# A change to a kernel

A Trainium2 kernel in Tile. Each change is traced through the code before it is run; then its result is given, and at the end why.

## The inputs

From the reference program:

~~~python
D_MODEL = 1024
BATCH = 1
SEQ = 1024
DEPTH = 2
CTX_LEN = 256
GRID_W = 64
EPS = 1e-6
MIN_FORGET = 1e-20
D_MIX = D_MODEL
HG_HEADS = 4
HG_DIM = 64
HG_WIDTH = HG_HEADS * HG_DIM
HG_CHUNK = 64
MLA_HEADS = 6
MLA_NOPE = 64
MLA_ROPE = 32
MLA_V = 64
MLA_Q_RANK = 256
MLA_KV_RANK = 128
MLA_WIDTH = MLA_HEADS * MLA_V
NA_HEADS = 6
NA_DIM = 64
NA_WIDTH = NA_HEADS * NA_DIM
NA_WIN_R = 8
NA_WIN_C = 16
HG_IN = 5 * HG_WIDTH
MLA_IN = MLA_Q_RANK + MLA_KV_RANK + MLA_ROPE
NA_IN = 3 * NA_WIDTH
D_IN = HG_IN + MLA_IN + NA_IN
ROPE_BASE = 10000.0
Q_BLOCK = 128
N_EXPERTS = 16
EC_CAPACITY = 2
F_EXPERT = 1024
kernel_name = 'hybrid_hgrn2_mla_natten_ec_dit'
_drawn_inputs = setup_inputs
def setup_inputs(seed: int = 0) -> dict:
    key = jax.random.key(seed)
    ks = jax.random.split(key, 22)
    def nrm(k, shape, scale):
        return jax.random.normal(k, shape, jnp.float32) * scale
    return {
        'x': nrm(ks[0], (BATCH, SEQ, D_MODEL), 1.0),
        'c': nrm(ks[1], (BATCH, D_MODEL), 1.0),
        'ctx': nrm(ks[2], (BATCH, CTX_LEN, D_MODEL), 1.0),
        'c_ctx': nrm(ks[3], (D_MODEL,), 1.0),
        'ada_w': nrm(ks[4], (DEPTH, D_MODEL, 6 * D_MODEL), 0.5 * D_MODEL ** -0.5),
        'ada_b': nrm(ks[5], (DEPTH, 6 * D_MODEL), 0.02),
        'norm_mix_g': 1.0 + nrm(ks[6], (DEPTH, D_MODEL), 0.02),
        'norm_ffn_g': 1.0 + nrm(ks[7], (DEPTH, D_MODEL), 0.02),
        'w_in': nrm(ks[8], (DEPTH, D_MODEL, D_IN), D_MODEL ** -0.5),
        'hgrn_lb_logits': nrm(ks[9], (2, DEPTH, HG_WIDTH), 0.1),
        'hgrn_onorm_g': 1.0 + nrm(ks[10], (DEPTH, HG_DIM), 0.02),
        'mla_qnorm_g': 1.0 + nrm(ks[11], (DEPTH, MLA_Q_RANK), 0.02),
        'mla_w_uq': nrm(ks[12], (DEPTH, MLA_Q_RANK, MLA_HEADS * (MLA_NOPE + MLA_ROPE)), MLA_Q_RANK ** -0.5),
        'mla_kvnorm_g': 1.0 + nrm(ks[13], (DEPTH, MLA_KV_RANK), 0.02),
        'mla_w_ukv': nrm(ks[14], (DEPTH, MLA_KV_RANK, MLA_HEADS * (MLA_NOPE + MLA_V)), MLA_KV_RANK ** -0.5),
        'na_rpb': nrm(ks[15], (DEPTH, NA_HEADS, 2 * NA_WIN_R - 1, 2 * NA_WIN_C - 1), 0.1),
        'w_out': nrm(ks[16], (DEPTH, D_MIX, D_MODEL), D_MIX ** -0.5),
        'router_w': nrm(ks[17], (DEPTH, D_MODEL, N_EXPERTS), D_MODEL ** -0.5),
        'exp_w1': nrm(ks[18], (DEPTH, N_EXPERTS, D_MODEL, F_EXPERT), D_MODEL ** -0.5),
        'exp_w3': nrm(ks[19], (DEPTH, N_EXPERTS, D_MODEL, F_EXPERT), D_MODEL ** -0.5),
        'exp_w2': nrm(ks[20], (DEPTH, N_EXPERTS, F_EXPERT, D_MODEL), F_EXPERT ** -0.5),
        'final_norm_g': 1.0 + nrm(ks[21], (D_MODEL,), 0.02),
    }
def setup_inputs(seed=0):
    import zlib
    import numpy as np
    out = dict(_drawn_inputs(seed))
    spreads = {}
    factors = {'ada_b': 2.783,
     'norm_mix_g': 7.059,
     'norm_ffn_g': 5.713,
     'hgrn_lb_logits': 6.769,
     'hgrn_onorm_g': 8.0,
     'mla_qnorm_g': 8.0,
     'mla_kvnorm_g': 8.0,
     'na_rpb': 8.0,
     'final_norm_g': 2.746}
    for name, (base, spread) in spreads.items():
        noise = np.random.default_rng([zlib.crc32(name.encode()), seed]).standard_normal(out[name].shape)
        drawn = base * np.exp(spread * noise) if base else spread * noise
        out[name] = __import__('jax').numpy.asarray(drawn.astype(out[name].dtype))
    for name, factor in factors.items():
        out[name] = (out[name] * factor).astype(out[name].dtype)
    return out
~~~

## The kernel

This version passes the check below. Parts that the changes do not touch are left out, as marked.

~~~python
import numpy as np
from contextlib import ExitStack
import concourse.bass as bass
import concourse.tile as tile
from concourse import mybir
F32 = mybir.dt.float32
F32R = mybir.dt.float32r
BF16 = mybir.dt.bfloat16
I32 = mybir.dt.int32
U32 = mybir.dt.uint32
AF = mybir.ActivationFunctionType
OP = mybir.AluOpType
# ... lines 13 to 18 left out
NT = 10
# ... lines 20 to 121 left out
class Net:
# ... lines 123 to 174 left out
    def layer(self, l):
# ... lines 176 to 178 left out
        self.nq = NT if self.wc else 8
        self.A, self.SH, self.GF = self.mods[l]
        with ExitStack() as es:
# ... lines 182 to 186 left out
            nqt = self.nq * 128
# ... lines 188 to 282 left out
    def gate_rows(self, pool, n, r, name, g=None):
# ... lines 284 to 287 left out
        for h in range(2):
# ... lines 289 to 291 left out
            nc.vector.tensor_copy(sel, self.ident[:, row:row + 1].to_broadcast([128, 128]))
# ... lines 293 to 378 left out
    def project(self, es):
        nc, l, I = self.nc, self.l, self.I
        hp = es.enter_context(self.pool("hT", side="right"))
        wc, nq = self.wc, self.nq
        nqt = nq * 128
# ... lines 384 to 444 left out
        self.nav = self.dr.tile([NT, 128, 384], F32, name=f"nav{l}")
# ... lines 446 to 485 left out
        self.hv = self.dr.tile([NT, 128, 256], F32, name=f"hv{l}")
        self.gd = self.dr.tile([2, 128, nqt], F32, name=f"hgate{l}")
        if l > 0:
# ... lines 489 to 492 left out
            nc.vector.tensor_tensor(lb, lb, mx[:, :, :, None].to_broadcast([128, 2, 2, DEPTH]), op=OP.subtract)
# ... lines 494 to 496 left out
            nc.vector.tensor_tensor(lb, lb, mx[:, :, :, None].to_broadcast([128, 2, 2, DEPTH]), op=OP.mult)
# ... lines 498 to 520 left out
        tokens(256, 256, [(t, 0, emit) for t in range(NT)])
# ... lines 522 to 526 left out
        tokens(2464, 384, [(t, 0, emit_v) for t in range(NT)])
# ... lines 528 to 535 left out
        lg = lp.tile([128, 3], F32, name="lg")
        nc.sync.dma_start(lg[:, 0:2], I["qg"][l])
        nc.sync.dma_start(lg[:, 2:3], I["kg"][l])
        def hv(a):
            return a.rearrange("p (h x k) -> p h x k", h=2, x=2)
        def emit_c(t, ps):
# ... lines 542 to 570 left out
            for j in range(4):
                if j < 2 and t >= nq:
# ... lines 573 to 578 left out
                if j < 3:
                    nc.scalar.mul(s[:, :n], pt[:, :n], lg[:, j:j + 1])
# ... lines 581 to 584 left out
        tokens(1280, 416, [(t, 0 if t < nq else 256, emit_c) for t in range(NT)])
# ... lines 586 to 608 left out
    def hgrn(self, fill):
        nc, l, I = self.nc, self.l, self.I
        hg = self.hg_es.enter_context(self.pool("hg", bufs=1))
        self.St = hg.tile([128, NT, 2, 2, 128], F32, name="St")
        for hh in range(2):
            nc.gpsimd.memset(self.St.rearrange("p t c d e -> p (t c d) e")[64 * hh:64 * hh + 64, :, 64 - 64 * hh:128 - 64 * hh], 0.0)
        self.Ttot = hg.tile([128, 2, 2, NT], F32, name="Ttot")
        self.hA = self.dr.tile([NT, 128, 512], F32, name=f"hA{l}")
        self.hF = [self.dr.tile([2, 128, self.nq * 128], F32, name=f"hF{l}{d}") for d in range(2)]
# ... lines 618 to 651 left out
    def hgrn_out(self, fill):
        nc, l, I = self.nc, self.l, self.I
        St, Ttot = self.St, self.Ttot
        self.mixHd = self.dr.tile([2, 128, self.nq * 128], F32, name=f"mixH{l}")
        order = ([8, 9] + list(range(8)), [9, 8] + list(range(7, -1, -1)))
        before = {(d, cur): (o[n - 1] if n else None) for d, o in enumerate(order) for n, cur in enumerate(o)}
        with ExitStack() as es:
# ... lines 659 to 674 left out
            for t in range(NT):
                chain(0, order[0][t])
                chain(1, order[1][t])
            for t0, nt in [(4, 4), (0, 4)] + ([(8, 2)] if self.wc else []):
# ... lines 679 to 687 left out
                for c in range(2):
# ... lines 689 to 709 left out
                    nc.scalar.copy(rb[:, :2 * nt], sd[:, :2 * nt, None].to_broadcast([128, 2 * nt, 64]))
# ... lines 711 to 722 left out
    def hgrn_group(self, wk, w, t0, nt, masks):
# ... lines 724 to 726 left out
        withq = t0 < self.nq
# ... lines 728 to 784 left out
        for lev in range(HGRN_LEVELS):
# ... lines 786 to 792 left out
            if withq:
# ... lines 794 to 801 left out
                if lev < 5:
                    nc.vector.copy_predicated(
                        A[:, :nt * 128].rearrange("p (a i) -> p a i", i=32),
                        masks[:, lev][:, None, :].to_broadcast([128, nt * 4, 32]),
# ... lines 806 to 810 left out
            for d in range(2):
                od, ev = (1, 0) if d == 0 else (0, 1)
                sh = [128, 2, nb, h]
                if withq:
                    a = blk(F[d])[:, :, :, od]
                    nc.vector.tensor_tensor(a, a, tots[d][:, :, :, ev, None].to_broadcast(sh), op=OP.mult)
                a = blk(K[d])[:, :, :, ev]
                nc.gpsimd.tensor_tensor(a, a, tots[d][:, :, :, od, None].to_broadcast(sh), op=OP.mult)
# ... lines 819 to 907 left out
    def values(self, pr):
# ... lines 909 to 914 left out
        nc.vector.tensor_copy(rb, rr[:, :, None].to_broadcast([128, 2, 64]))
# ... lines 916 to 930 left out
    def na(self):
        nc, l, I = self.nc, self.l, self.I
        nq = self.nq
        with ExitStack() as es:
# ... lines 935 to 939 left out
            V = one.tile([128, NT, 384], F32, name="naV")
            prep = {}
            def prepare(c, rnd=nc.gpsimd.tensor_copy):
                sp = prep[c] = {}
                def load():
                    for nm, src, n in (("q", self.naq, nq * 128), ("k", self.nak, 1280)):
# ... lines 946 to 967 left out
                for b in (0, 2, 1):
                    t0, n = TOKB[b]
                    for hh in range(2):
                        for nm, lim in (("k", 1280), ("q", nq * 128)):
# ... lines 972 to 974 left out
            def unit(c, t, hh, pr):
# ... lines 976 to 1011 left out
                def exp():
                    if hh == 0:
                        pr["sums"] = self.sm.tile([128, 2], F32, name="sums")
                    P = st["P"] = wk.tile([128, 832], F32, name="P", tag="P", bufs=2)
# ... lines 1016 to 1024 left out
            for c in range(3):
                for t in range(nq):
# ... lines 1027 to 1044 left out
            per = 2 * nq
            for c in range(3):
                slot = [None] * per
                if c < 2:
                    for i, f in enumerate(pre[c]):
                        slot[per - 1 - len(pre[c]) + i if i else 0] = f
                bg += slot
# ... lines 1052 to 1057 left out
    def mla_loads(self, p):
        nc, l, I = self.nc, self.l, self.I
        nqt = self.nq * 128
# ... lines 1061 to 1070 left out
    def mla(self, pre):
        nc, l, I = self.nc, self.l, self.I
        nq = self.nq
        nqt = nq * 128
# ... lines 1075 to 1077 left out
        with ExitStack() as es:
            pr_ = es.enter_context(self.pool("mla_p", side="right"))
            V = pr_.tile([128, NT, 384], F32, name="mV")
# ... lines 1081 to 1135 left out
            def scores(b, j):
# ... lines 1137 to 1139 left out
                for hh in range(2):
# ... lines 1141 to 1146 left out
                    P = wk.tile([128, 512], F32, name="P", tag="P", bufs=10)
# ... lines 1148 to 1163 left out
            def end(b, part):
                nt = b.n // 128
                if part == 0:
# ... lines 1167 to 1173 left out
                    nc.scalar.copy(b.rb[:, :2 * nt], r[:, :2 * nt, None].to_broadcast([128, 2 * nt, 64]))
# ... lines 1175 to 1183 left out
            blocks = [Block(c, *q) for c in range(3) for q in cuts[c][:1] + ((TOKB[2],) if nq == NT else ()) + cuts[c][1:]]
# ... lines 1185 to 1263 left out
    def mla_project(self, es, qd, kd, V):
        nc, l, I = self.nc, self.l, self.I
        nq = self.nq
        nqt = nq * 128
# ... lines 1268 to 1302 left out
        qblocks = blocks if nq == NT else blocks[:2]
# ... lines 1304 to 1309 left out
                        s = src[b][k][:, t0:t0 + n] if nkc > 1 else src[b][:, t0:t0 + n]
                        self.mm(ps[:m, :n], W[a][:, k, c0:c0 + m], s, i == 0, i == 3 * nkc - 1)
                        i += 1
                emit(ps[:m, :n], slice(t0, t0 + n))
        def stage():
            return wk.tile([128, 512], F32, name="mst", tag="mst", bufs=4)
        def rope(i, c0, m):
            hold = {}
            def put(s, ts):
                n = ts.stop - ts.start
                nc.scalar.dma_start(qd[1][4 * i:4 * i + m // 32, :, ts].rearrange("h d n -> (h d) n"), s[:m, :n])
            def emit_a(ps, ts):
                s = stage()
                n = ts.stop - ts.start
                if ts.start < 1024:
                    nc.vector.tensor_tensor(s[:m, :n], ps, cosC[:m, ts], op=OP.mult)
                    hold[ts.start] = s
                else:
                    nc.scalar.mul(s[:m, :n], ps, SC)
                    put(s, ts)
            def emit_b(ps, ts):
                tmp = wk.tile([128, 512], F32, name="ropet", tag="ropet", bufs=2)
                nc.vector.tensor_tensor(tmp[:m], ps, sinC[:m, ts], op=OP.mult)
                s = hold[ts.start]
                nc.gpsimd.tensor_tensor(s[:m], s[:m], tmp[:m], op=OP.add)
                put(s, ts)
            up(ws["uq"], c0, m, cH, qblocks, 2, emit_a)
            up(ws["uq"], c0 + m, m, cH, blocks[:2], 2, emit_b)
        def nope(c, q, k):
            def emit_q(ps, ts):
                s = stage()
                n = ts.stop - ts.start
                nc.scalar.mul(s[:, :n], ps, SC)
                nc.scalar.dma_start(qd[0][2 * c:2 * c + 2, :, ts].rearrange("h d n -> (h d) n"), s[:, :n])
            def emit_k(ps, ts):
                s = stage()
                n = ts.stop - ts.start
                nc.vector.tensor_copy(s[:, :n], ps)
                nc.sync.dma_start(kd[2 * c:2 * c + 2, :, ts].rearrange("h d n -> (h d) n"), s[:, :n])
            if k:
                up(ws["ukv"], 128 * c, 128, vH, blocks, 1, emit_k)
            if q:
                up(ws["uq"], 128 * c, 128, cH, qblocks, 2, emit_q)
        yield stage()
        nope(0, False, True)
        rope(0, 384, 128)
        nope(0, True, False)
        yield
        nope(1, False, True)
        rope(1, 640, 64)
        yield
        nope(1, True, False)
        nope(2, True, True)
        yield
        for t in range(NT):
            ps = self.one()
            ts = slice(t * 128, t * 128 + 128)
            for m, (a, b) in enumerate(((0, 0), (0, 1), (1, 0))):
                self.mm(ps[:, :384], vH[b][:, ts], ws["ukv"][a][:, 0, 384:768], m == 0, m == 2)
            nc.scalar.copy(V[:, t], ps[:, :384])
            yield
    def w_out(self, es):
        nc, l, I = self.nc, self.l, self.I
        nq = self.nq
        self.rp = es.enter_context(self.pool("route"))
        rp = self.rp
        self.xd[l] = (self.dr.tile([L, D], F32, name=f"xd{l}"), self.dr.tile([NCTX, D], F32, name=f"xc{l}"))
        self.xn = (self.dr.tile([L, D], F32, name=f"xn{l}"), self.dr.tile([NCTX, D], F32, name=f"xnc{l}"))
        aff = rp.tile([128, NT, 16], F32, name="aff")
        self.aff = aff
        self.posT = rp.tile([128, NT, 16], F32, name="posT")
        self.aux = rp.tile([128, NT, 16, 5], BF16, name="aux")
        cst = {}
        for n, sh, dt in (("esame", [128, 128], F32), ("eless", [128, 128], F32), ("quarter", [128, 1], F32),
                          ("cbits", [128, 24], F32), ("cstep", [128, 24], F32), ("tokid", [128, 10, 2], F32)):
            cst[n] = rp.tile(sh, dt, name=n)
            nc.sync.dma_start(cst[n], I[n])
        cst["slot"] = rp.tile([128, 2, 128], BF16, name="slot")
        cst["esameR"] = rp.tile([128, 128], F32R, name="esameR")
        nc.vector.tensor_copy(cst["esameR"], cst["esame"])
# ... lines 1390 to 1396 stand in the diff
            ww = e2.enter_context(self.pool("wos"))
            wk = e2.enter_context(self.pool("wok", bufs=2))
            for k in range(len(self.WH), 8):
                self.wo_load(ww, k, f"woH{k}", f"woL{k}")
            WH, WL = self.WH, self.WL
            rw = gp.tile([128, 8, 16], F32, name="rw")
            nc.sync.dma_start(rw, I["rw"][l])
            iota = gp.tile([128, 2, 128], F32, name="iota")
            nc.sync.dma_start(iota, I["iota"])
            nc.vector.tensor_copy(cst["slot"], iota)
            esum = gp.tile([128, 16], F32, name="esum")
            nc.sync.dma_start(esum, I["esum"])
            gA = {}
            rA, rS = {}, {}
            def router(r):
                rA[r] = gp.tile([128, 8, 32], F32, name=f"rA{r}")
                nc.gpsimd.memset(rA[r][:, :, 16:], 0.0)
                rS[r] = gp.tile([128, 16], F32, name=f"rS{r}")
                tmp = gp.tile([128, 8, 16], F32, name="rtmp", tag="rtmp")
                ones = gp.tile([128, 128], F32, name="ones", tag="ones")
                nc.gpsimd.memset(ones, 1.0)
                sh = [128, 8, 16]
                nc.gpsimd.tensor_tensor(rA[r][:, :, :16], rw, self.A[:, 1, r, :, None].to_broadcast(sh), op=OP.mult)
                nc.gpsimd.tensor_tensor(tmp, rw, self.SH[:, 1, r, :, None].to_broadcast(sh), op=OP.mult)
                ps = self.one()
                for k in range(8):
                    self.mm(ps[:, :16], ones, tmp[:, k], k == 0, k == 7)
                nc.vector.tensor_copy(rS[r], ps[:, :16])
            order = ([8, 9] if self.wc else []) + list(range(8))
            for t in order:
                r = 0 if t < 8 else 1
                rows = slice(t * 128, t * 128 + 128) if t < 8 else slice((t - 8) * 128, (t - 7) * 128)
                mH = wk.tile([128, 8, 128], F32R, name="mH", tag="mH")
                mL = wk.tile([128, 8, 128], F32R, name="mL", tag="mL")
                for m, c in ((self.mixH, 0), (self.mixN, 5), (self.mixM, 2)):
                    cs = slice(c, c + m.shape[1])
                    self.split(mH[:, cs], mL[:, cs], self.mix0[t] if c == 0 and t in self.mix0 else m[:, :, t * 128:(t + 1) * 128])
                xt = wk.tile([128, 1024], F32, name="xt", tag="xt")
                nc.sync.dma_start(xt, self.x_src(l, t))
                pss = []
                for hf in range(2):
                    cs = slice(hf * 512, hf * 512 + 512)
                    ps = self.wide()
                    m = 0
                    for k in range(8):
                        for a, b in ((mH, WH), (mL, WH), (mH, WL)):
                            self.mm(ps, a[:, k], b[k][:, cs], m == 0, m == 23)
                            m += 1
                    pss.append(ps)
                if not gA:
                    for i in streams[::-1]:
                        gA[i] = self.gate_rows(gp, 2, i, f"gA{i}")
                        router(i)
                tmp = wk.tile([128, 1024], F32, name="tmp", tag="tmp", bufs=1)
                for hf, ps in enumerate(pss):
                    cs = slice(hf * 512, hf * 512 + 512)
                    nc.vector.tensor_tensor(tmp[:, cs], ps, gA[r][:, cs], op=OP.mult)
                    nc.vector.tensor_tensor(xt[:, cs], xt[:, cs], tmp[:, cs], op=OP.add)
                nc.sync.dma_start(self.xd[l][r][rows], xt)
                xT = wk.tile([128, 8, 128], F32, name="xT", tag="xT", bufs=1)
                for hf in range(2):
                    pt = self.one()
                    for k in range(4):
                        nc.tensor.transpose(pt[:, k * 128:(k + 1) * 128], xt[:, (4 * hf + k) * 128:(4 * hf + k + 1) * 128], self.ident)
                    (nc.vector.tensor_copy if hf else nc.scalar.copy)(
                        xT[:, 4 * hf:4 * hf + 4].rearrange("p a b -> p (a b)"), pt)
                pl = self.one()
                for k in range(8):
                    p = 32 * (k % 4)
                    self.mm(pl[p:p + 32, :128], rA[r][:, k], xT[:, k], k < 4, k >= 4, tile_position=(0, p))
                pz = wk.tile([128, 128], F32, name="pz", tag="pz")
                nc.scalar.copy(pz, pl[:, :128])
                self.mm(pl[:, 128:144], pz, esum, True, True)
                xn, rs = self.norm_rows(wk, xt)
                nc.sync.dma_start(self.xn[r][rows], xn)
                nc.vector.scalar_tensor_tensor(lg[:, t], pl[:, 128:144], rs, rS[r], op0=OP.mult, op1=OP.add)
                if t == 9:
                    self.softmax(lg, 8, 2)
                    ctx = self.route(8, 2, 32)
                if self.wc and t < 8:
                    for _ in range(4):
                        next(ctx, None)
            self.softmax(lg, 0, 7)
            self.softmax(lg, 7, 1)
# ... lines 1481 to 1489 left out
        if f"aff{l}" in self.dbg:
            nc.sync.dma_start(self.dbg[f"aff{l}"], aff[:, :nq])
            nc.sync.dma_start(self.dbg[f"pos{l}"], self.posT[:, :nq])
    def softmax(self, lg, t0, nt):
        nc, rp = self.nc, self.rp
        z, a = lg[:, t0:t0 + nt], self.aff[:, t0:t0 + nt]
        m = rp.tile([128, 8], F32, name="rmx", tag="rmx", bufs=2)[:, :nt]
        sh = [128, nt, 16]
        if nt == 1:
            s = rp.tile([128, 1], F32, name="rsum", tag="rsum")
# ... lines 1500 to 1504 left out
        nc.vector.tensor_reduce(m, z, op=OP.max, axis=AX.X)
        nc.vector.tensor_tensor(z, z, m[:, :, None].to_broadcast(sh), op=OP.subtract)
        nc.scalar.activation(a, z, AF.Exp)
        nc.vector.tensor_reduce(m, a, op=OP.add, axis=AX.X)
        nc.vector.reciprocal(m, m)
        nc.vector.tensor_tensor(a, a, m[:, :, None].to_broadcast(sh), op=OP.mult)
    def route(self, t0, nt, k):
        nc, rp, cst = self.nc, self.rp, self.cst
        P = nt * 16
        a16 = self.aff[:, t0:t0 + nt].rearrange("p t e -> p (t e)")
        pt = self.one()
        nc.tensor.transpose(pt[:P, :128], a16, self.ident)
        S = rp.tile([128, 128], F32, name="S", tag="S")[:P]
        nc.vector.tensor_copy(S, pt[:P, :128])
        def small(nm, n, dt=F32):
            return rp.tile([128, n], dt, name=nm, tag=nm)[:P]
        junk = small("rjunk", 128)
        part = small("rpart", 128, I32)
        over = [small(f"rover{r}", 128, BF16) for r in range(3)]
        hi, lo, low = small("rhi", 128), small("rlo", 128), small("rlow", 128)
        cur, inc, base, cnt, m3 = small("cur", 1), small("incf", 1), [small("cbase0", 3), small("cbase1", 3)], small("cnt", 4, F32R), small("m3", 3)
        nc.vector.tensor_scalar(part, S.bitcast(I32), 14, None, op0=OP.logical_shift_right)
        nc.vector.tensor_copy(hi, part)
        nc.vector.tensor_scalar(part, S.bitcast(I32), 16383, None, op0=OP.bitwise_and)
        nc.vector.tensor_copy(lo, part)
        nc.vector.memset(inc, 0.0)
        nc.vector.tensor_copy(cnt[:, 3:4], inc)
        def digits(src, n, start):
            nc.vector.memset(cur, start)
            nc.vector.tensor_scalar(base[(n - 1) % 2], cst["cbits"][:P, 3 * n - 3:3 * n], start, None, op0=OP.add)
            for s in range(n - 1, -1, -1):
                b = base[s % 2]
                for r in range(3):
                    nc.vector.scalar_tensor_tensor(over[r], src, inc, b[:, r:r + 1].to_broadcast([P, 128]), op0=OP.subtract, op1=OP.is_ge,
                                                   accum_out=cnt[:, r:r + 1])
                pc = self.one()
                self.mm(pc[:P, :4], cst["esameR"][:P, :P], cnt, True, True)
                nc.vector.tensor_tensor(cur, cur, inc, op=OP.add)
                if s:
                    nc.vector.tensor_scalar(base[(s - 1) % 2], cst["cbits"][:P, 3 * s - 3:3 * s], cur, None, op0=OP.add)
                nc.vector.scalar_tensor_tensor(m3, pc[:P, :3], float(k) - 0.5, cst["cstep"][:P, 3 * s:3 * s + 3], op0=OP.is_ge,
                                               op1=OP.mult, accum_out=inc)
                yield s
            nc.vector.tensor_tensor(cur, cur, inc, op=OP.add)
        yield from digits(hi, 8, 0.0)
        nc.vector.memset(inc, 0.0)
        nc.vector.tensor_scalar(low, hi, cur, 32768.0, op0=OP.is_gt, op1=OP.mult)
        nc.vector.tensor_scalar(junk, hi, cur, None, op0=OP.is_equal)
        nc.vector.scalar_tensor_tensor(junk, lo, 1.0, junk, op0=OP.add, op1=OP.mult)
        nc.vector.tensor_tensor(low, low, junk, op=OP.add)
        yield from digits(low, 7, 1.0)
        gt = rp.tile([128, 128], F32, name="gt", tag="rhi")[:P]
        eq = rp.tile([128, 128], F32, name="eq", tag="rlo")[:P]
        c2 = rp.tile([128, 2], F32, name="c2", tag="c2")[:P]
        nc.vector.tensor_scalar(gt, low, cur, None, op0=OP.is_gt, op1=OP.add, accum_out=c2[:, 0:1])
        nc.vector.tensor_scalar(eq, low, cur, None, op0=OP.is_equal, op1=OP.add, accum_out=c2[:, 1:2])
        pc = self.one()
        self.mm(pc[:P, 0:2], cst["eless"][:P, :P], c2, True, False)
        self.mm(pc[:P, 1:2], cst["esame"][:P, :P], c2[:, 0:1], False, True)
        yield
        sg = rp.tile([128, 128], F32, name="sg", tag="rjunk")[:P]
        sc = rp.tile([128, 128], F32, name="scn", tag="scn")[:P]
        nc.vector.tensor_tensor_scan(sg, gt, gt, 0.0, op0=OP.add, op1=OP.bypass)
        nc.vector.tensor_tensor_scan(sc, eq, eq, 0.0, op0=OP.add, op1=OP.bypass)
        rest = rp.tile([128, 128], F32, name="grest", tag="grest")
        src = a16
        for i in range(3):
            g = self.aux[:, t0:t0 + nt, :, 2 + i].rearrange("p t e -> p (t e)")
            nc.vector.tensor_copy(g, src)
            if i < 2:
                nc.vector.tensor_tensor(rest[:, :P], src, g, op=OP.subtract)
                src = rest[:, :P]
        off = rp.tile([128, 2], F32, name="off", tag="off")[:P]
        nc.vector.tensor_copy(off, pc[:P, 0:2])
        nc.vector.scalar_tensor_tensor(sg, sg, off[:, 0:1], gt, op0=OP.add, op1=OP.mult)
        nc.vector.scalar_tensor_tensor(sc, sc, off[:, 1:2], eq, op0=OP.add, op1=OP.mult)
        nc.vector.tensor_tensor(sc, sc, sg, op=OP.add)
        pt = self.one()
        nc.tensor.transpose(pt[:, :P], sc, self.ident[:P, :P])
        nc.vector.tensor_copy(self.posT[:, t0:t0 + nt].rearrange("p t e -> p (t e)"), pt[:, :P])
# ... lines 1585 to 1592 stand in the diff
        v = rp.tile([128, 8], F32, name="slv", tag="slv", bufs=8)
        nc.vector.tensor_copy(v[:, :5], ps[:, :5])
        idx = rp.tile([128, 2], I32, name="idx", tag="idx", bufs=8)
        nc.vector.scalar_tensor_tensor(idx[:, 0:1], v[:, 1:2], 128.0, v[:, 0:1], op0=OP.mult, op1=OP.add)
        if r:
            nc.vector.scalar_tensor_tensor(idx[:, 1:2], idx[:, 0:1], 4.0, cst["quarter"], op0=OP.mult, op1=OP.add)
        nc.vector.tensor_tensor(v[:, 5:6], v[:, 2:3], v[:, 3:4], op=OP.add)
        nc.vector.tensor_tensor(v[:, 6:7], v[:, 5:6], v[:, 4:5], op=OP.add)
        return v[:, 6:7], idx
    def moe(self):
        nc, l, I = self.nc, self.l, self.I
        wc = self.wc
        streams = [(0, 0, 8, 128)] + ([(1, 8, 2, 32)] if wc else [])
        nx = 160 if wc else 128
        with ExitStack() as es:
            end = l == DEPTH - 1
            raws = es.enter_context(self.pool("raw", bufs=NRAW if wc else NRAW1))
            high = es.enter_context(self.pool("high", bufs=NHIGH if wc else NHIGH1))
            wk = es.enter_context(self.pool("moe", bufs=2))
            width = 1280 if wc else 1024
            turn = [0]
            def load(nm, e, pool=None):
                first = e == 0 and nm == "w1"
                out = []
                for i in range(4):
                    raw = (pool or raws).tile([128, 2, 1024], F32, name="ew", tag=f"ew{i}" if pool else "ew")
                    nc.sync.dma_start(raw, I[nm][l, e, i * 256:(i + 1) * 256].rearrange("(k p) f -> p k f", p=128))
                    for k in range(2):
                        H = high.tile([128, 1024], F32R, name="ewH", tag="ewH")
                        Lo = high.tile([128, 1024], F32R, name="ewL", tag="ewL")
                        nc.scalar.copy(H, raw[:, k])
                        turn[0] += 1
                        (nc.gpsimd if first or turn[0] % 6 == 0 else nc.vector).tensor_tensor(
                            Lo, raw[:, k], H.bitcast(F32), op=OP.subtract)
                        out.append((H, Lo, raw[:, k]))
                return out
            def quarters(d):
                return d.rearrange("n (q c) -> (n q) c", q=4)
            def fetch(e):
                st = []
                for r, t0, nt, k in streams:
                    gate, idx = self.slots(e, r, t0, nt)
                    g = wk.tile([128, 256 if r else 1024], F32, name="xg", tag=f"xg{r}", bufs=XB if end else 2)
                    nc.gpsimd.indirect_dma_start(out=g, out_offset=None, in_=quarters(self.xn[1]) if r else self.xn[0],
                                                 in_offset=bass.IndirectOffsetOnAxis(ap=idx[:, r:r + 1], axis=0))
                    st.append((r, k, gate, idx, g))
                return st
            def turned(st, cuts=1):
                out = []
                for r, k, gate, idx, g in st:
                    x = wk.tile([128, 8, k], F32, name="xT", tag=f"xT{r}", bufs=1 + r)
                    if r:
                        pt = self.one()
                        for j in range(2):
                            nc.tensor.transpose(pt[:, j * 128:(j + 1) * 128], g[:, j * 128:(j + 1) * 128], self.ident)
                        for z, op in ((self.A, OP.mult), (self.SH, OP.add)):
                            nc.vector.tensor_tensor(
                                x.rearrange("p (q j) t -> p j q t", j=2),
                                pt[:, :256].rearrange("p (j q t) -> p j q t", j=2, q=4) if op is OP.mult else x.rearrange("p (q j) t -> p j q t", j=2),
                                z[:, 1, 1].rearrange("p (q j) -> p j q", j=2)[:, :, :, None].to_broadcast([128, 2, 4, 32]), op=op)
                        out.append([x[:, i] for i in range(8)])
                        continue
                    H = wk.tile([128, 8, k], F32R, name="xH", tag="xH")
                    Lo = wk.tile([128, 8, k], F32R, name="xL", tag="xL")
                    for half in range(2):
                        pt = self.one()
                        for q in range(4):
                            dc = 4 * half + q
                            nc.tensor.transpose(pt[:, q * k:(q + 1) * k], g[:k, dc * 128:(dc + 1) * 128], self.ident[:k, :k])
                        for q in range(4):
                            dc = 4 * half + q
                            a, s = self.A[:, 1, r, dc:dc + 1], self.SH[:, 1, r, dc:dc + 1]
                            if q % 2:
                                nc.scalar.activation(x[:, dc], pt[:, q * k:(q + 1) * k], AF.Identity, scale=a, bias=s)
                            else:
                                nc.vector.tensor_scalar(x[:, dc], pt[:, q * k:(q + 1) * k], a, s, op0=OP.mult, op1=OP.add)
                        if cuts == 2:
                            z = slice(4 * half, 4 * half + 4)
                            self.split(H[:, z], Lo[:, z], x[:, z])
                    if cuts == 1:
                        self.split(H, Lo, x)
                    out.append((H, Lo))
                return out
            def product(W, xs):
                ps = [self.wide() for _ in xs + xs[:1]]
                H, Lo = xs[0]
                for k0 in range(0, 8, CTXK):
                    for k in range(k0, k0 + CTXK):
                        WH, WL, _ = W[k]
                        for hf in range(2):
                            cs = slice(hf * 512, hf * 512 + 512)
                            for m, (a, w) in enumerate(((H, WH), (Lo, WH), (H, WL))):
                                self.mm(ps[hf], a[:, k], w[:, cs], k + m == 0, k == 7 and m == 2)
                    for k in range(k0, k0 + CTXK if len(xs) > 1 else k0):
                        for q in range(4):
                            self.mm(ps[2][32 * q:32 * q + 32, :256], xs[1][k], W[k][2][:, q * 256:q * 256 + 256], k == 0, k == 7,
                                    tile_position=(0, 32 * q))
                return [ps[0], ps[1]] + [p[:, :256] for p in ps[2:]]
            spans = [slice(0, 512), slice(512, 1024)] + ([slice(1024, 1280)] if wc else [])
            def act_turned(act):
                H = wkB.tile([128, 8, 128], F32R, name="aH", tag="aH", bufs=AB if end else 2)
                Lo = wkB.tile([128, 8, 128], F32R, name="aL", tag="aL", bufs=AB if end else 2)
                for half in range(2):
                    pt = self.one()
                    for q in range(4):
                        nc.tensor.transpose(pt[:, q * 128:(q + 1) * 128], act[:, half * 512 + q * 128:half * 512 + (q + 1) * 128],
                                            self.ident)
                    ks = slice(4 * half, 4 * half + 4)
                    self.split(H[:, ks].rearrange("p a b -> p (a b)"), Lo[:, ks].rearrange("p a b -> p (a b)"), pt)
                out = [(H, Lo)]
                if wc:
                    pt = self.one()
                    for q in range(2):
                        nc.tensor.transpose(pt[:, q * 128:(q + 1) * 128], act[:, 1024 + q * 128:1152 + q * 128], self.ident)
                    c = wkB.tile([128, 2, 4, 32], F32, name="aC", tag="aC")
                    nc.vector.tensor_copy(c.rearrange("p j q t -> p (j q t)"), pt[:, :256])
                    out.append([c[:, k % 2, k // 2] for k in range(8)])
                return out
            def last_norm(x):
                junk = wkB.tile([128, 1024], F32, name="junk", tag="junk", bufs=1)
                ss = self.sm.tile([128, 1], F32, name="ss")
                nc.scalar.activation(junk, x, AF.Square, accum_out=ss)
                nc.scalar.activation(ss, ss, AF.Sqrt, scale=1.0 / D, bias=self.eps)
                nc.vector.reciprocal(ss, ss)
                nc.vector.scalar_tensor_tensor(x, x, ss, fg, op0=OP.mult, op1=OP.mult)
            def finish():
                for i in range(4):
                    rows = slice(256 * i, 256 * i + 256)
                    x = raws.tile([128, 2, 1024], F32, name="ew", tag="ew")
                    nc.sync.dma_start(x, self.xd[l][0][rows].rearrange("(k p) c -> p k c", p=128))
                    for k in range(2):
                        last_norm(x[:, k])
                        nc.sync.dma_start(self.out[256 * i + 128 * k:256 * i + 128 * k + 128], x[:, k])
            def second(e, st, act):
                aT = act_turned(act)
                final = end and e == NE - 1
                ps = product(load("w2", e), aT)
                if final:
                    row = wkB.tile([128, 1024], F32, name="row", bufs=1)
                    at = bass.IndirectOffsetOnAxis(ap=st[0][3][:, 0:1], axis=0)
                    nc.gpsimd.indirect_dma_start(out=row, out_offset=None, in_=self.xd[l][0], in_offset=at)
                    finish()
                y = wkB.tile([128, width], F32, name="y", tag="y", bufs=1)
                for p, c, i in zip(ps, spans, (0, 0, 1)):
                    gate = st[i][2]
                    nc.vector.scalar_tensor_tensor(y[:, c], p, gate, self.gF[:, c], op0=OP.mult, op1=OP.mult)
                if final:
                    nc.vector.tensor_tensor(row, row, y, op=OP.add)
                    last_norm(row)
                    nc.gpsimd.indirect_dma_start(out=self.out, in_=row, in_offset=None, out_offset=at)
                    return
                for r, k, gate, idx, g in st:
                    dst, src, ix = (self.xd[l][0], y[:, :1024], idx[:, 0:1]) if r == 0 else (
                        quarters(self.xd[l][1]), y[:, 1024:], idx[:, 1:2])
                    nc.gpsimd.indirect_dma_start(out=dst, in_=src, in_offset=None,
                                                 out_offset=bass.IndirectOffsetOnAxis(ap=ix, axis=0), compute_op=OP.add)
# ... lines 1749 to 1754 stand in the diff
            if end:
                fg = wkB.tile([128, 1024], F32, name="fg", bufs=1)
                nc.sync.dma_start(fg, bass.AP(tensor=I["fg"].tensor, offset=I["fg"].offset, ap=[[0, 128], [1, D]]))
            before = None
            for e in range(NE):
                nxt = fetch(e + 1) if e + 1 < NE else None
                p1 = product(W if e == 0 else load("w1", e), xT)
                act = wkB.tile([128, width], F32, name="act", tag="act")
                for p, c in zip(p1, spans):
                    nc.scalar.activation(act[:, c], p, AF.Silu)
                if before and (end or e + 1 < NE):
                    second(*before)
                xT_next = turned(nxt) if nxt else None
                p3 = product(load("w3", e), xT)
                for p, c in zip(p3, spans):
                    nc.vector.tensor_tensor(act[:, c], act[:, c], p, op=OP.mult)
                if e + 1 == NE and not end:
                    second(*before)
                before = e, st, act
                st, xT = nxt, xT_next
            second(*before)
def program(tc, I, out, dbg=None, stop=None):
    n = Net(tc, I, out, dbg)
    n.stop = stop
    n.run()
def kernel(**inputs):
    import concourse.bacc as bacc
    from concourse.bass_utils import run_bass_kernel_spmd
    arrays = layouts(**inputs)
    nc = bacc.Bacc("TRN2", target_bir_lowering=False, num_devices=1)
    I = {n: nc.dram_tensor(f"in_{n}", a.shape, mybir.dt.from_np(a.dtype), kind="ExternalInput").ap()
         for n, a in arrays.items()}
    out = nc.dram_tensor("out_0_dram", (L, D), F32, kind="ExternalOutput").ap()
    with tile.TileContext(nc) as tc:
        program(tc, I, out)
    r = run_bass_kernel_spmd(nc, [{f"in_{n}": a for n, a in arrays.items()}], core_ids=[0])
    return np.asarray(r.results[0]["out_0_dram"]).reshape(1, L, D)
~~~

## The check

Each version is built for the chip and then run in the instruction-level simulator with its race detector on. The run must end, and the outputs must be finite and agree with the reference within bounds. A version can fail by a data race, a semaphore race, a deadlock, NaN or inf, wrong values, a read of memory that it has not written, or a refusal by the build. The simulator fills memory that was never written with NaN and refuses most reads of bytes that still belong to an earlier tile. Tile gives a tile its slot at its first write; tiles of one tag take their slots in the order in which the code first writes them, while other ready work may be reordered; a deadlock over slots is found when the kernel is built. The race detector takes semaphore waits and drains, with what follows from them, as order. Queue order serves between TensorE's matmuls and transposes, except in the row-tile case below; on another engine it does not order a compute instruction's write after an earlier compute instruction's read, whatever the distance. It also counts as data races, when nothing orders them, two engines on one PSUM bank and 32-partition quadrant, reads included; two matmuls from different row tiles of one tiling mode into one bank and quadrant; and two Pool instructions in which different Q7 cores both read or both write the same 16 partitions, the cores being counted from each operand's start partition. A wait on an engine's compute instruction covers its earlier compute instructions. Most reads of SBUF or PSUM bytes last written under another tensor's name are refused, padding included.

## Change 1, to the kernel above

~~~diff
--- before.py
+++ after.py
@@ -1390,7 +1390,7 @@
         self.cst = cst
         nc.vector.tensor_copy(self.aux[:, :, :, 0:2], cst["tokid"][:, :, None, :].to_broadcast([128, NT, 16, 2]))
         self.gF = rp.tile([128, 1280], F32, name="gF")
-        lg = rp.tile([128, NT, 16], F32, name="lg")
+        lg = rp.tile([128, NT, 16], F32, name="lg", tag="lg")
         streams = range(2 if self.wc else 1)
         with ExitStack() as e2:
             gp = e2.enter_context(self.pool("gateA"))
@@ -1585,8 +1585,8 @@
     def slots(self, e, r, t0, nt):
         nc, rp, cst = self.nc, self.rp, self.cst
         oh = rp.tile([128, 8, 128], BF16, name="oh", tag="oh", bufs=2)[:, :nt]
-        for t in range(nt):
-            nc.vector.tensor_scalar(oh[:, t], cst["slot"][:, r], self.posT[:, t0 + t, e:e + 1], None, op0=OP.is_equal)
+        nc.vector.tensor_tensor(oh, cst["slot"][:, r, None, :].to_broadcast([128, nt, 128]),
+                                self.posT[:, t0:t0 + nt, e, None].to_broadcast([128, nt, 128]), op=OP.is_equal)
         ps = self.one()
         for t in range(nt):
             self.mm(ps[:, :5], oh[:, t], self.aux[:, t0 + t, e], t == 0, t == nt - 1)
@@ -1749,6 +1749,9 @@
             with self.tc.manual_schedule():
                 st = fetch(0)
                 xT = turned(st, 2)
+                later = self.rp.tile([128, NT, 16], F32, name="posT2", tag="lg")
+                nc.vector.tensor_copy(later[:, :self.nq], self.posT[:, :self.nq])
+                self.posT = later
             with self.pool("moefirst") if end else ExitStack() as ep:
                 W = load("w1", 0, ep if end else None)
             wkB = es.enter_context(self.pool("moeB", bufs=2))
~~~

### Trace

1. The diff in order.
   - Hunk 1: `lg` in pool `rp` receives the explicit tag `"lg"`; the shape stays [128, 10, 16] F32, 640 bytes per partition.
   - Hunk 2: in `slots`, `nt` `tensor_scalar` instructions become one `tensor_tensor` with `is_equal`, writing `oh` from `cst["slot"]` and `self.posT`, both broadcast.
   - Hunk 3: inside `manual_schedule`, a tile `posT2` of tag `"lg"` is written from `posT[:, :nq]`, and `self.posT` is rebound to it.

2. Hunk 1: does another tile of `rp` use that tag? The printed tags are rmx, rsum, S, the r* names, gt's `rhi`, eq's `rlo`, c2, scn, grest, off, oh, slv and idx. The other `lg` belongs to pool `lp` in `project`. Only `lg` and `posT2` share the tag, with equal shape and dtype, so the slot does not grow.

3. Hunk 2, shapes. For r = 0, nt = 8: `oh` is [128, 8, 128]. `cst["slot"][:, 0, None, :]` is [128, 1, 128], broadcast over t with step 0 and then step 1. `posT[:, 0:8, e, None]` is [128, 8, 1], with step 16 over t and step 0 over the last axis. For r = 1, t0 = 8, nt = 2: `oh[:, :2]`, slot row 1, `posT[:, 8:10, e]`. An integer followed by None is a form already present in `tots[d][:, :, :, ev, None]`, and a None in the middle in `cst["tokid"][:, :, None, :]`.

4. Are values preserved? Before, element (t, j) was slot[r, j] == posT[t0+t, e] per partition; the new patterns pair the same elements, first trip t = 0, middle t = 4, last t = 7. The bf16 slot numbers are unchanged, and the Trainium skill's Vector page says that compute is FP32 internal, so bf16 against F32 compares as before. The result 0 or 1 is exact in BF16, with no accumulation.

5. Is the operand mix legal? `tensor_tensor(rest[:, :P], src, g, op=OP.subtract)` already combines F32 and BF16 on this engine. The Vector page warns of two SBUF inputs that start in different quadrants; both start at partition 0 here, so the hang condition is not met. Nothing of this instruction is in PSUM.

6. Ordering around `oh`: PE matmuls read `oh[:, t]` after the single write, and Tile records this read-after-write. With bufs=2 the third `oh` waits for the matmuls of the first. One write instead of eight covers every [:, :nt] element the matmuls read, and the remaining columns are never read.

7. Hunk 3, slot. Does anything hold `lg` past the copy? Its printed accessors are the `scalar_tensor_tensor` writing `lg[:, t]` and `softmax`, where the max, the subtract and the Exp use z. After Exp, only `a` in `aff` goes on. `route` reads `aff`, and its end writes `posT`, which the copy reads. So even by data dependence these accessors lie upstream of the copy, and `lg`'s release needs nothing that follows it. Lines 1481 to 1489 are left out, and the nt == 1 branch of softmax too; both stand earlier in the code than `moe`. No wait cycle can be formed from the printed lines.

8. Is `rp` still open? `slots` itself allocates `oh` from `self.rp` during `moe` for every e, so the pool lives until then. `posT2` is created there before that last use.

9. Is a byte of `posT2` read unwritten? With wc, nq = 10: the copy writes t 0..9, and the streams read 0:8 and 8:10. Without wc, nq = 8: the copy writes 0..7, and streams contains only (0, 0, 8, 128). Planes 8 and 9, which would still carry `lg`'s name, have no reader. The source planes were written by `route(8, 2, 32)` or the stream 0 route, the same planes that `fetch(0)` needs.

10. Rebinding: `fetch(0)` precedes it and uses the old `posT`; `fetch(1)` to `fetch(15)` use `later`, read after the copy by Tile's tracking. The copy does not change values. The next layer's `w_out` assigns a new `self.posT`. The Vector instructions of `turned` just before the copy share no bytes with it.

11. Forecast: the riskiest new access is the read of `later[:, 8:10]` in the slot that `lg` held; `later[:, :self.nq]` with nq = 10 exactly when stream 1 exists closes it. The broadcast compare keeps values and is legal on its engine. A pass is expected, with the left-out lines a small remainder.

Verdict before the run: it passes the check (chance of passing: 90 in 100).

### Result

The version passed the check.

## Why change 1 passed

A near version read memory that it had not written, or went out of bounds:

~~~text
RuntimeError: Attempt to read data for sbuf tensor posT_27692 (id: 3936) accessed memory that's potentially conflicting with
  - sum_27172 (line 1153, 
~~~

From that version to this one:

~~~diff
--- before.py
+++ after.py
@@ -1751,5 +1751,5 @@
                 xT = turned(st, 2)
                 later = self.rp.tile([128, NT, 16], F32, name="posT2", tag="lg")
-                nc.vector.tensor_copy(later, self.posT)
+                nc.vector.tensor_copy(later[:, :self.nq], self.posT[:, :self.nq])
                 self.posT = later
             with self.pool("moefirst") if end else ExitStack() as ep:
~~~

The easiest place to break is the copy into `later`. In the layer where `self.wc` is false, `self.nq` is 8 (`self.nq = NT if self.wc else 8`), yet `posT` has `NT` = 10 planes. The visible writer of `posT` is the end of `route`, which writes only `self.posT[:, t0:t0 + nt]`, and planes 8 and 9 belong to the context stream that this layer does not route. The near version copied the whole tile, `nc.vector.tensor_copy(later, self.posT)`, and the simulator refused the read: "Attempt to read data for sbuf tensor posT_27692" on bytes conflicting with `sum_27172`, an earlier tensor's name. The message does not give the offsets, but the repair changes only this copy, and it leaves out exactly planes 8 and 9 where `nq` is 8, so the refused bytes lie there.

The line `nc.vector.tensor_copy(later[:, :self.nq], self.posT[:, :self.nq])` reads only the planes that were routed. The later readers match: `streams` in `moe` holds `(0, 0, 8, 128)` alone without `wc`, so `slots` reads planes 0 to 7; with `wc`, `nq` is 10 and all are copied. The rule, that most reads of SBUF or PSUM bytes last written under another tensor's name are refused, comes from the check's text and the message.

The broadcast compare keeps the pairing of slot number and position, and `lg` is finished before the copy: `posT` derives from it through `softmax` and `route`.

On a chip. No chip run of this version is shown, and a pass in the simulator leaves that open.

The trace in hindsight. The forecast was right. Step 9 decided it: it tested `nq` of 10 and 8 against the planes that the streams read and said that planes 8 and 9 have no reader, and that the source planes are those the routes wrote. The near run fits that step: dropping the bound brings the refused read. The result settles the doubt about the slot shared with `lg` in step 7, which rested partly on left-out lines, and the legality of the broadcast operands in steps 3 and 5. Two details are wrong without touching the verdict. Step 9 says that planes 8 and 9 of `posT2` would still carry `lg`'s name without `wc`; in that layer the printed code writes `lg` only for t 0 to 7, so those bytes were not written as `lg` either, and they still have no reader. Step 2's list of printed tags leaves out cur, incf, cbase0, cbase1, cnt and m3, which `small` also takes from `rp`; none of them is `lg`, so its conclusion holds.

To carry over. When a tile is copied whole into a new name, check for every layer or mode which of its planes were written; bound the copy to those, and check that later readers stay within them.
